# A change to a kernel

A Trainium2 kernel in raw Bass. Each change is traced through the code before it is run; then its result is given, and at the end why.

## The inputs

From the reference program:

~~~python
D_MODEL = 1024
BATCH = 1
SEQ = 512
DEPTH = 2
CHUNK = 64
N_META = 16
EPS = 1e-6
NEG = -1e30
D_FF = 2816
MIX_A = D_MODEL // 2
CONV_W = 3
B_HEADS = 8
B_KV_HEADS = 2
B_GROUP = B_HEADS // B_KV_HEADS
B_HEAD_DIM = 64
WINDOW = 128
WINDOW_CHUNKS = WINDOW // CHUNK
N_BUCKETS = 32
MAX_DIST = 128
POOL_WIDTH = D_MODEL // 2
POOL_GROUPS = 4
POOL_GROUP_DIM = POOL_WIDTH // POOL_GROUPS
POOL_WINDOWS = (2, 4, 8, 16)
M_HEADS = 4
M_HEAD_DIM = 128
M_WIDTH = M_HEADS * M_HEAD_DIM
N_EVEN = (DEPTH + 1) // 2
N_ODD = DEPTH // 2
EV_IN = 3 * MIX_A + B_HEADS * B_HEAD_DIM + 2 * B_KV_HEADS * B_HEAD_DIM
EV_CAT = MIX_A + B_HEADS * B_HEAD_DIM
OD_IN = POOL_WIDTH + 4 * M_WIDTH + 2 * M_HEADS
OD_CAT = POOL_WIDTH + M_WIDTH
kernel_name = 'hybrid_conv_swa_pool_mlstm_macaron'
_drawn_inputs = setup_inputs
def setup_inputs(seed: int = 0) -> dict:
    key = jax.random.key(seed)
    ks = jax.random.split(key, 17)
    f32 = jnp.float32
    def nrm(k, shape, s):
        return jax.random.normal(k, shape, f32) * s
    x = nrm(ks[0], (BATCH, SEQ, D_MODEL), 1.0)
    meta_tokens = nrm(ks[1], (N_META, D_MODEL), 1.0)
    rel_bias = nrm(ks[2], (N_BUCKETS, B_HEADS), 0.3)
    norm_gains = 1.0 + nrm(ks[3], (DEPTH, 3, D_MODEL), 0.02)
    final_norm = 1.0 + nrm(ks[4], (D_MODEL,), 0.02)
    ffn_w_gate = nrm(ks[5], (DEPTH, 2, D_MODEL, D_FF), D_MODEL ** -0.5)
    ffn_w_up = nrm(ks[6], (DEPTH, 2, D_MODEL, D_FF), D_MODEL ** -0.5)
    ffn_w_down = nrm(ks[7], (DEPTH, 2, D_FF, D_MODEL), D_FF ** -0.5)
    ev_w_in = nrm(ks[8], (N_EVEN, D_MODEL, EV_IN), D_MODEL ** -0.5)
    ev_conv_w = nrm(ks[9], (N_EVEN, CONV_W, MIX_A), CONV_W ** -0.5)
    ev_sinks = nrm(ks[10], (N_EVEN, B_HEADS), 0.5)
    ev_w_out = nrm(ks[11], (N_EVEN, EV_CAT, D_MODEL), EV_CAT ** -0.5)
    od_w_in = nrm(ks[12], (N_ODD, D_MODEL, OD_IN), D_MODEL ** -0.5)
    f_bias = jnp.broadcast_to(jnp.linspace(3.0, 6.0, M_HEADS, dtype=f32), (N_ODD, M_HEADS))
    od_b_gates = jnp.concatenate([jnp.zeros((N_ODD, M_HEADS), f32), f_bias], axis=-1) \
        + nrm(ks[13], (N_ODD, 2 * M_HEADS), 0.1)
    od_pool_w = nrm(ks[14], (N_ODD, POOL_GROUPS, POOL_GROUP_DIM, POOL_GROUP_DIM), POOL_GROUP_DIM ** -0.5)
    od_pool_scale = 0.5 + nrm(ks[15], (N_ODD, POOL_WIDTH), 0.05)
    od_w_out = nrm(ks[16], (N_ODD, OD_CAT, D_MODEL), OD_CAT ** -0.5)
    return {'x': x, 'meta_tokens': meta_tokens, 'rel_bias': rel_bias, 'norm_gains': norm_gains,
            'final_norm': final_norm, 'ffn_w_gate': ffn_w_gate, 'ffn_w_up': ffn_w_up, 'ffn_w_down': ffn_w_down,
            'ev_w_in': ev_w_in, 'ev_conv_w': ev_conv_w, 'ev_sinks': ev_sinks, 'ev_w_out': ev_w_out,
            'od_w_in': od_w_in, 'od_b_gates': od_b_gates, 'od_pool_w': od_pool_w,
            'od_pool_scale': od_pool_scale, 'od_w_out': od_w_out}
def setup_inputs(seed=0):
    import zlib
    import numpy as np
    out = dict(_drawn_inputs(seed))
    spreads = {}
    factors = {'final_norm': 2.871, 'ev_sinks': 8.0, 'od_pool_scale': 3.196}
    for name, (base, spread) in spreads.items():
        noise = np.random.default_rng([zlib.crc32(name.encode()), seed]).standard_normal(out[name].shape)
        drawn = base * np.exp(spread * noise) if base else spread * noise
        out[name] = __import__('jax').numpy.asarray(drawn.astype(out[name].dtype))
    for name, factor in factors.items():
        out[name] = (out[name] * factor).astype(out[name].dtype)
    return out
~~~

## The kernel

This version passes the check below. Parts that the changes do not touch are left out, as marked.

~~~python
import concourse.bass as bass
from concourse import mybir
from contextlib import ExitStack
F32 = mybir.dt.float32
F32R = mybir.dt.float32r
ALU = mybir.AluOpType
ACT = mybir.ActivationFunctionType
AX = mybir.AxisListType
P = 128
D_MODEL = 1024
D_FF = 2816
N_META = 16
# ... lines 13 to 16 left out
KT = D_MODEL // P
FT = D_FF // P
HALF = L // 2
BACK = 256
FRONT = L - BACK
RING = 4
CW = 8 * P
CHUNKS_UP = 2 * FT
# ... lines 25 to 54 left out
for _q in range(4):
    for _p in range(3):
        _first = len(JOBS)
        if (_q, _p) != (0, 0):
            JOBS += [(_q, _p, "up", _j) for _j in range(PASS_F[_p] // 2)]
# ... lines 60 to 159 left out
def tiles_before(tile, slot=None):
    slot = acc_slot(tile) if slot is None else slot
    return max([u + 1 for u in range(tile) if acc_slot(u) == slot], default=0)
HD = 64
TABLE = 320
REL0 = 191
KEYS = 208
GROUPS = [(None, 0)] + [(b, hh) for b in range(4) for hh in range(2)]
MH = 4
MC = 4
M_SCALE = float(P) ** -0.5
POOL_WINDOWS = (2, 4, 8, 16)
OD_ORDER = [("gates", 0), ("q", 0), ("q", 1), ("k", 0), ("v", 0), ("k", 1), ("v", 1), ("p", 0), ("p", 1),
            ("k", 2), ("v", 2), ("q", 2), ("k", 3), ("v", 3), ("q", 3), ("p", 2), ("p", 3),
            ("o", 0), ("o", 1), ("o", 2), ("o", 3)]
# ... lines 175 to 180 stand in the diff
def head_slot_keys(b):
    if b is None:
        return N_META, 0, 0
    if b == 0:
        return N_META, P, N_META
    return N_META, 3 * HD, N_META + HD * (2 * b - 1)
def trunk(nc, x_dram, gains, w_gu, w_dn, ev_in, ev_out, od_in, od_out, conv_w, sinks, rel_bias, gate_b, pool_w,
          pool_scale, ident_in, onehot_in, causal_in, sel_in, out):
    table_dram = nc.dram_tensor("bias_table", [P, 8, TABLE], F32, kind="Internal").ap()
    with ExitStack() as ctx:
        def sb(name, shape, dt=F32):
            return ctx.enter_context(nc.sbuf_tensor(name, shape, dt))
        def sem(name):
            return ctx.enter_context(nc.semaphore(name))
        x = sb("x", [P, KT, L])
# ... lines 196 to 203 left out
        rms = sb("rms", [P, L])
        gate = sb("gate", [P, L])
        ss = sb("ss", [P, L])
# ... lines 207 to 210 left out
        sq = sb("sq", [P, L])
        up = sb("up", [P, L])
# ... lines 213 to 217 left out
        ones = sb("ones", [P, P])
        ident = sb("ident", [P, P])
# ... lines 220 to 243 left out
        def arena(base, end):
            at = [base]
            def place(name, shape, dt=F32):
# ... lines 247 to 249 left out
                t = nc.alloc_sbuf_tensor_at(name, shape, dt, offset=at[0])
                at[0] += (size + 31) // 32 * 32
                assert at[0] <= end, name
# ... lines 253 to 304 left out
        cols = sb("cols", [P, 12, MH])
# ... lines 306 to 310 left out
        gates, f_abs, gates_low = sq, ss, up
        pool_u, pool_d = gate, (up[:, :], spare[:, 2, 0:L])
        o_sig, y_mem = ss, sq
        psum = ctx.enter_context(nc.psum_tensor("psum", [P, 8, 512], F32))
        x_in = [sem(f"x_in{j}") for j in range(KT)]
        gains_in, table_in, const_in = sem("gains_in"), sem("table_in"), sem("const_in")
        half_in, half_high, half_low = sem("half_in"), sem("half_high"), sem("half_low")
        raw_in = [sem(f"raw_in{j}") for j in range(RING + 1)]
        table_out, bias_in, odd_in, stored = sem("table_out"), sem("bias_in"), sem("odd_in"), sem("stored")
        ones_set = sem("ones_set")
        table_done, table_ready = sem("table_done"), sem("table_ready")
        wh_ready, wl_ready, chunk_done = sem("wh_ready"), sem("wl_ready"), sem("chunk_done")
        acc_free = sem("acc_free")
        xh_ready, xl_ready = sem("xh_ready"), sem("xl_ready")
        sq_ready, ss_ready, ss_zero, up_squares = sem("sq_ready"), sem("ss_ready"), sem("ss_zero"), sem("up_squares")
        ss_high, ss_low = sem("ss_high"), sem("ss_low")
        stat_done, root_ready, rms_ready = sem("stat_done"), sem("root_ready"), sem("rms_ready")
# ... lines 328 to 333 stand in the diff
        s_done, s_used, top_ready, exp_ready = sem("s_done"), sem("s_used"), sem("top_ready"), sem("exp_ready")
        probs_ready, pt_done, pt_ready = sem("probs_ready"), sem("pt_done"), sem("pt_ready")
        pv_done, at_h, at_l = sem("pv_done"), sem("at_h"), sem("at_l")
        z_ready, conv_ready, cv_h, cv_l = sem("z_ready"), sem("conv_ready"), sem("cv_h"), sem("cv_l")
        gates_ready, softplus_ready, rows_ready, rowexp_ready = sem("gates_ready"), sem("softplus_ready"), sem("rows_ready"), sem("rowexp_ready")
        cols_done, cols_ready = sem("cols_done"), sem("cols_ready")
        rows_zero, rows_high, rows_low, sel_ready = sem("rows_zero"), sem("rows_high"), sem("rows_low"), sem("sel_ready")
        tok_done, tok_ready, kw_ready = sem("tok_done"), sem("tok_ready"), sem("kw_ready")
        spread_done, darg_ready, decay_ready, qw_ready = sem("spread_done"), sem("darg_ready"), sem("decay_ready"), sem("qw_ready")
        h_turned, v_ones, vmeta_ready, kv_done = sem("h_turned"), sem("v_ones"), sem("vmeta_ready"), sem("kv_done")
        sd_ready, state_ready, num_done, outcome, h_ready = sem("sd_ready"), sem("state_ready"), sem("num_done"), sem("outcome"), sem("h_ready")
        pool_ready, pool_done, po_h, po_l = sem("pool_ready"), sem("pool_done"), sem("po_h"), sem("po_l")
        sig_ready, yd_ready, yd_h, yd_l = sem("sig_ready"), sem("yd_ready"), sem("yd_h"), sem("yd_l")
        a11_high, s3_high, s2_high = sem("a11_high"), sem("s3_high"), sem("s2_high")
        s1_high, s4_high, a22_high = sem("s1_high"), sem("s4_high"), sem("a22_high")
        s3_added, s1_added, s2_sum, s4_sum = sem("s3_added"), sem("s1_added"), sem("s2_sum"), sem("s4_sum")
# ... lines 350 to 371 left out
        def width(real):
            return BACK if real else HALF
        def std_product(f):
            return up2 if f == STD_F - 1 else up[:, :]
# ... lines 376 to 383 left out
        def back(slot, part):
            return psum[:, 2 * slot + 1, BACK * part:BACK * (part + 1)]
# ... lines 386 to 388 left out
            return ss_parts[:, part, :]
        def gain(v, m):
            return g_sb[:, bass.ds(KT * v + m, 1)]
        def quarter(t, slot, g):
            if is_down(g):
                return t[:, slot, :].rearrange("p (s c) -> p s c", s=2)[:, :, 0:reach(g) * P]
            return t[:, slot, :]
        def raw_quarter(kind, g):
            return quarter(raw, raw_slot(kind, g), g)
        def weights_of(q, g, i, k):
            _, p, _, d = JOBS[g]
            if is_down(g):
                c0 = (PASS_F0[p] + reach(g) * k) * P
                return w_dn[q * KT + 2 * d + 4 * i:q * KT + 2 * d + 4 * i + 2, :, c0:c0 + reach(g) * P].rearrange("s p c -> p s c")
            at = q * CHUNKS_UP + 2 * group_f(g)[i]
# ... lines 404 to 409 stand in the diff
            return xs, m
        def folded(f, j, part, real):
            return hf[:, j, HIDDEN_AT[f], part, 0:width(real)]
        def unfolded(f, j, real):
            return hw[:, j, HIDDEN_AT[f], 1, 0:width(real)]
        def real_from(name):
            return name == "od_out" or name[:4] == "ffn3"
        def store(queue, first, count, a, b):
            dst = out[first:first + count, :, a - N_META:b - N_META].rearrange("m p t -> p m t")
            queue.dma_start(dst, x[:, first:first + count, a:b]).then_inc(stored, 16)
        @block.sync
        def _(sp):
            def freed(key):
                before = RAW_BEFORE[key]
                if before is None:
# ... lines 425 to 441 left out
            def load(n, src, cols=CW):
                slot = n % RING
                freed(n)
                sp.dma_start(raw[:, slot, 0:cols], src).then_inc(raw_in[slot], 16)
# ... lines 446 to 508 left out
            for dst, src in ((ident[:, :], ident_in), (sink_sb[:, :], sinks), (conv_sb[:, :], conv_w),
# ... lines 510 to 546 left out
            a, b = ENDS[0]
            sp.wait_ge(out_ready, 4)
# ... lines 549 to 551 left out
            sp.wait_ge(out_ready, 6)
            store(sp, 6, 2, a, b)
            a, b = ENDS[1]
            for first, count, ready in ((0, 2, 2), (2, 2, 4), (6, 2, 6)):
                sp.wait_ge(out_ready, 6 + ready)
# ... lines 557 to 559 left out
        def _(act):
# ... lines 561 to 575 left out
            def warm(function):
                at = warmed[0]
                warmed[0] += 1
                act.wait_ge(ones_set, 1)
                act.activation(root_warm[:, at:at + 1], ones[:, 0:1], function)
# ... lines 581 to 635 left out
            def split_x(v, m, to):
                parts_of, at = to(m)
                act.activation(parts_of[:, at, 0, :], x[:, m, :], ACT.Copy, scale=gain(v, m)).then_inc(xh_ready, 1)
            def gained(v, m, real):
                at = B11 if m < 4 else B21
                act.activation(ff[:, at:at + 2, m % 4, 0:width(real)], halves(x[:, m, :], real), ACT.Copy,
                               scale=gain(v, m)).then_inc(xg_ready, 1)
            def first_forms(q, j, real):
# ... lines 644 to 646 left out
                act.activation(ff[:, T2, j, 0:w], ff[:, T1, j, 0:w], ACT.Copy, scale=-1.0).then_inc(t1_negative, 1)
# ... lines 648 to 651 left out
            def square(v, i, m, real=False):
# ... lines 653 to 655 left out
                act.activation(sq[:, lo:L], x[:, m, lo:L], ACT.Square).then_inc(sq_ready, 1)
            def high_sum(v):
                act.wait_ge(ss_ready, KT * (v + 1))
                act.activation(ss_part(0), ss[:, :], ACT.Copy).then_inc(ss_high, 1)
            def root(v, real=False):
                act.wait_ge(stat_done, v + 1)
                act.activation(two(rms[:, :], real), acc(3, real), ACT.Sqrt, scale=1.0 / D_MODEL,
                               bias=eps_sb[:, 0:1]).then_inc(root_ready, 1)
            def pair_root(v, real):
                act.wait_ge(stat_done, v + 1)
                for h in range(2):
                    last = act.activation(halves(rms, real)[:, h, :], psum[:, 4 * h + 3, 0:width(real)], ACT.Sqrt,
                                          scale=1.0 / D_MODEL, bias=eps_sb[:, 0:1])
                last.then_inc(root_ready, 1)
# ... lines 670 to 691 left out
            def p7_copy(n, real):
                to = halves((up2 if n % 2 else gate2), real)[:, 1, :]
                act.wait_ge(p7_done, n + 1)
                act.activation(to, psum[:, 4 * (n % 2) + 3, 0:width(real)], ACT.Copy, scale=-1.0).then_inc(p7_out, 1)
            def u_negative(n, real):
                to = halves((up2 if n % 2 else gate2), real)[:, 0, :]
                act.wait_ge(p6_done, n + 1)
                act.activation(to, psum[:, 4 * (n % 2) + 2, 0:width(real)], ACT.Copy, scale=-1.0).then_inc(u_out, 1)
            def hidden_high(g, real, b):
# ... lines 701 to 705 left out
                else:
                    act.wait_ge(a_out, 2 * g + 2)
                    act.activation(hs[:, k, 0, lo:L], up[:, lo:L], ACT.Copy).then_inc(hidden_highs, 1)
            def fold_a_highs(g, real):
                j = JOBS[g][3]
                act.wait_ge(a_out, 2 * g + 2)
                act.activation(folded(B11, j, 0, real), halves(up, real)[:, 0, :], ACT.Copy)
# ... lines 713 to 991 left out
            def down(q, p):
# ... lines 993 to 998 left out
                if last:
                    warm(ACT.Sqrt)
                for i in range(KT):
# ... lines 1002 to 1005 left out
                    if x_next and i == 7:
                        warm(ACT.Sqrt)
                    if not real:
                        act.wait_ge(chunk_done, n + 2 * i + 2)
                        act.wait_ge(acc_free, t + i)
                        act.activation(spare[:, 2, 0:BACK], back(i % 4, 1), ACT.Copy).then_inc(down_back, 1)
# ... lines 1012 to 1019 left out
                    elif last and i < KT - 1:
# ... lines 1021 to 1023 left out
                        act.activation(xm, xm, ACT.Copy, scale=gain(6, i)).then_inc(x_gained, 1)
# ... lines 1025 to 1048 left out
            def out_tiles(name, q):
                n, t, g, real = CHUNK[name], TILE[name], ENTERED[q], real_from(name)
                for i in range(KT):
                    if i == 7:
                        warm(ACT.Sqrt)
# ... lines 1054 to 1086 left out
            warm(ACT.Sqrt)
            act.wait_ge(ss_zero, 1)
            for m in range(KT):
                if m >= 2:
                    act.wait_ge(ss_ready, m - 1)
                act.activation((sq, up)[m % 2][:, :], x[:, m, :], ACT.Square).then_inc(sq_ready, 1)
# ... lines 1093 to 1198 left out
            for s in range(OD_TILES):
                next_high(CHUNK["od_in"] + s)
                if s == 1:
# ... lines 1202 to 1206 left out
                    act.activation(f, f, ACT.Exp, scale=-1.0).then_inc(act_step, 1)
                    act.wait_ge(act_step, 2)
                    act.activation(f, f, ACT.Ln, bias=1.0).then_inc(softplus_ready, 1)
                if s == 5:
                    act.wait_ge(rows_ready, 1)
                    for c in range(MC):
                        t0 = N_META + P * c
                        last = act.activation(r_w[:, t0:t0 + P], r_m[:, t0:t0 + P], ACT.Exp, scale=-1.0,
# ... lines 1215 to 1219 left out
                    act.activation(r_b[:, N_META:L], r_b[:, N_META:L], ACT.Exp, scale=-1.0).then_inc(rowexp_ready, 1)
                    act.wait_ge(rows_zero, 1)
                    act.activation(row_parts[0:MH, 0, :], r_m[:, N_META:L], ACT.Copy, scale=-1.0)
# ... lines 1223 to 1244 left out
                if s in POOL_SLOT:
                    g = POOL_SLOT.index(s)
                    act.wait_ge(pool_done, g + 1)
                    act.activation(hs[:, g, 0, N_META:L], psum[:, POOL_BANK[g], :], ACT.Copy,
                                   scale=pools_sb[:, g:g + 1]).then_inc(po_h, 1)
                if s >= 17:
                    h = s - 17
                    act.wait_ge(acc_free, TILE["od_in"] + s + 1)
                    act.activation(o_sig[:, N_META:L], o_sig[:, N_META:L], ACT.Sigmoid).then_inc(sig_ready, 1)
                    act.wait_ge(yd_ready, h + 1)
                    act.activation(hs[:, 4 + h, 0, N_META:L], y_mem[:, N_META:L], ACT.Copy).then_inc(yd_h, 1)
            out_tiles("od_out", 3)
            groups(3)
            down(3, 2)
            for h, (a, b) in enumerate(ENDS):
# ... lines 1260 to 1269 stand in the diff
        def _(pool):
            steps = [0]
            def link(ins):
                steps[0] += 1
                ins.then_inc(pool_step, 1)
                pool.wait_ge(pool_step, steps[0])
            def clear_ss(v):
                if v:
                    pool.wait_ge(stat_done, v)
                pool.memset(ss[:, :], 0.0).then_inc(ss_zero, 1)
                pool.wait_ge(ss_zero, v + 1)
            def accumulate_s3(g):
                slot = raw_slot("s3", g)
                pool.wait_ge(raw_in[slot], RAW_COUNT["s3", g])
                pool.dma_start(landing("s3", g), weights_of(JOBS[g][0], g, 1, 0), accum_op=ALU.add).then_inc(s3_added, 16)
# ... lines 1285 to 1322 left out
            for s in range(OD_TILES):
# ... lines 1324 to 1327 left out
                if s in A2_SLOT:
# ... lines 1329 to 1331 left out
                    for c in range(3):
                        pool.tensor_scalar(k_w[:, c, :], k_tok[:, c, :], cols[:, 4 + c, h:h + 1], None, ALU.mult)
                    pool.tensor_scalar(k_w[0:N_META, 3, :], k_tok[0:N_META, 3, :], cols[0:N_META, 7, h:h + 1],
                                       None, ALU.mult).then_inc(kw_ready, 1)
                if OD_ORDER[s][0] == "p":
                    g = OD_ORDER[s][1]
                    w = POOL_WINDOWS[g]
                    pool.wait_ge(acc_free, TILE["od_in"] + s + 1)
                    src, lo = pool_u[:, :], 1
                    for r in range(g + 1):
                        dst = spare[:, r % 2, 0:L]
                        link(pool.tensor_tensor(dst[:, lo:L], src[:, lo:L], src[:, lo - (1 << r):L - (1 << r)], ALU.add))
                        src, lo = dst, lo + (2 << r)
                    if g >= 2:
                        pool.wait_ge(pool_done, g - 1)
                    d = pool_d[g % 2]
                    link(pool.tensor_scalar(d[:, N_META:L], src[:, N_META:L], 1.0 / w, None, ALU.mult))
                    pool.tensor_tensor(d[:, N_META:L], d[:, N_META:L], pool_u[:, N_META:L],
                                       ALU.subtract).then_inc(pool_ready, 1)
            pool.wait_ge(yd_l, 4)
            clear_ss(5)
# ... lines 1353 to 1359 stand in the diff
        def _(dve):
            steps = [0]
            def link(ins):
                steps[0] += 1
                ins.then_inc(dve_step, 1)
                dve.wait_ge(dve_step, steps[0])
            def low(n):
                slot = n % RING
                dve.wait_ge(wh_ready, n + 1)
                for name in ENTRY.values():
                    if n == CHUNK[name] + 2:
                        dve.wait_ge(p5_done, 2 * groups_before_chunk(n))
                w = chunk_cols(n)
                dve.tensor_tensor(wl[:, slot, 0:w], raw[:, slot, 0:w], f32(wh[:, ring_high(n), 0:w]), ALU.subtract).then_inc(wl_ready, 1)
            def low_gates(n):
# ... lines 1375 to 1429 left out
            def add_square(v, i, real=False):
                lo = N_META if real else 0
                dve.wait_ge(sq_ready, i + (KT * v + 1))
                dve.tensor_tensor(ss[:, lo:L], ss[:, lo:L], sq[:, lo:L], ALU.add).then_inc(ss_ready, 1)
                dve.wait_ge(ss_ready, i + (KT * v + 1))
            def low_sum(v):
                dve.wait_ge(ss_high, SPLIT[v] + 1)
                dve.tensor_tensor(ss_part(1), ss[:, :], f32(ss_part(0)), ALU.subtract).then_inc(ss_low, 1)
            def low_x(v, m, to):
                dve.wait_ge(xh_ready, m + (KT * SPLIT[v] + 1))
                parts_of, at = to(m)
                dve.scalar_tensor_tensor(out=parts_of[:, at, 1, :], in0=x[:, m, :], scalar=gain(v, m),
                                         in1=f32(parts_of[:, at, 0, :]), op0=ALU.mult, op1=ALU.subtract).then_inc(xl_ready, 1)
# ... lines 1443 to 1478 left out
            def norm(v, real=False):
                dve.wait_ge(root_ready, v + 1)
                lo = N_META if real else 0
                dve.reciprocal(rms[:, lo:L], rms[:, lo:L]).then_inc(rms_ready, 1)
                dve.wait_ge(rms_ready, v + 1)
            def scaled(dst, slot, real=False):
                return dve.tensor_tensor(dst, acc(slot, real), two(rms[:, :], real), ALU.mult)
# ... lines 1486 to 1490 left out
            def down_residual(m, slot):
                downs[0] += 1
                dve.scalar_tensor_tensor(out=gate[:, 0:FRONT], in0=front(slot), scalar=0.5, in1=rms[:, 0:FRONT],
                                         op0=ALU.mult, op1=ALU.mult)
                dve.wait_ge(down_back, downs[0])
                link(dve.tensor_tensor(gate[:, FRONT:L], back(slot, 0), spare[:, 2, 0:BACK], ALU.add))
                link(dve.scalar_tensor_tensor(out=gate[:, FRONT:L], in0=gate[:, FRONT:L], scalar=0.5, in1=rms[:, FRONT:L],
                                              op0=ALU.mult, op1=ALU.mult))
                return dve.tensor_tensor(x[:, m, :], x[:, m, :], gate[:, :], ALU.add)
            def real_residual(m, slot):
                link(dve.scalar_tensor_tensor(out=gate[:, N_META:L], in0=acc(slot, True), scalar=0.5, in1=rms[:, N_META:L],
# ... lines 1502 to 1505 left out
            def c22(n, real):
# ... lines 1507 to 1509 left out
                if leads(g):
                    u = halves((up2 if n % 2 else gate2), real)[:, 0, :]
                    bank = psum[:, 4 * (n % 2) + 1, 0:width(real)]
                    dve.wait_ge(u_out, n + 1)
                    dve.wait_ge(p5_done, n + 1)
                    link(dve.tensor_tensor(bank, bank, u, ALU.subtract))
# ... lines 1516 to 1523 left out
            def gate_a_out(g, real):
                dve.wait_ge(p3_done, 2 * g + 1)
                dve.tensor_tensor(halves(gate, real), rows_a(0, real), halves(rms, real), ALU.mult).then_inc(a_out, 1)
            rooted = {}
            def gate_a_root(g, real):
                lo = N_META if real else 0
                dve.wait_ge(silu_done, 2 * ups_before(g) + 1)
                dve.tensor_tensor(gate[:, lo:L], gate[:, lo:L], rms[:, lo:L], ALU.mult).then_inc(dve_step, 1)
                steps[0] += 1
                rooted["a", g] = steps[0]
            def up_a_out(g, real):
                dve.wait_ge(p3_done, 2 * g + 2)
                if folds(g):
                    dve.wait_ge(dve_step, rooted["a", g])
                    dve.scalar_tensor_tensor(out=halves(up, real), in0=rows_a(4, real), scalar=0.5, in1=halves(gate, real),
                                             op0=ALU.mult, op1=ALU.mult).then_inc(a_out, 1)
                else:
                    dve.wait_ge(silu_done, 2 * ups_before(g) + 1)
                    dve.tensor_tensor(halves(up, real), rows_a(4, real), halves(gate, real), ALU.mult).then_inc(a_out, 1)
            def gate_b_scale(g, real):
                lo = N_META if real else 0
                dve.wait_ge(c21_out, 2 * g + 1)
                dve.tensor_tensor(gate2[:, lo:L], gate2[:, lo:L], rms[:, lo:L], ALU.mult).then_inc(b_scaled, 1)
            def gate_b_root(g, real):
                lo = N_META if real else 0
                dve.wait_ge(silu_done, 2 * ups_before(g) + 2)
                dve.tensor_tensor(gate2[:, lo:L], gate2[:, lo:L], rms[:, lo:L], ALU.mult).then_inc(dve_step, 1)
# ... lines 1551 to 1570 left out
            def hidden_low(g, real, b):
# ... lines 1572 to 1577 left out
                else:
                    dve.wait_ge(hidden_highs, count + 1)
                    source = up
                dve.tensor_tensor(hs[:, k, 1, lo:L], source[:, lo:L], f32(hs[:, k, 0, lo:L]), ALU.subtract).then_inc(hl_ready, 1)
            def fold_first(g, real):
                j = JOBS[g][3]
                dve.wait_ge(a_out, 2 * g + 2)
                dve.tensor_tensor(unfolded(T1, j, real), halves(up, real)[:, 0, :], halves(up, real)[:, 1, :],
                                  ALU.subtract).then_inc(fold_summed, 1)
            def fold_a_lows(g, real):
                j = JOBS[g][3]
                dve.wait_ge(fold_high, 2 * turned_before(g) + 1)
                dve.tensor_tensor(folded(B11, j, 1, real), halves(up, real)[:, 0, :], f32(folded(B11, j, 0, real)), ALU.subtract)
                dve.tensor_tensor(folded(T1, j, 1, real), unfolded(T1, j, real), f32(folded(T1, j, 0, real)),
                                  ALU.subtract).then_inc(fold_low, 1)
            def fold_others(g, real):
                j, count = JOBS[g][3], 4 * turned_before(g)
                dve.wait_ge(b_up, ups_before(g) + 1)
                dve.tensor_tensor(unfolded(T3, j, real), halves(up2, real)[:, 1, :], halves(up, real)[:, 1, :],
                                  ALU.subtract).then_inc(fold_summed, 1)
                dve.wait_ge(fold_summed, count + 2)
                dve.scalar_tensor_tensor(out=unfolded(T2, j, real), in0=unfolded(T3, j, real), scalar=-1.0,
                                         in1=halves(up, real)[:, 0, :], op0=ALU.mult, op1=ALU.subtract).then_inc(fold_summed, 1)
# ... lines 1601 to 1952 left out
            dve.memset(ones[:, :], 1.0).then_inc(ones_set, 1)
            dve.wait_ge(ones_set, 1)
            dve.tensor_copy(ones_r[:, :], ones[:, :]).then_inc(ones_set, 1)
# ... lines 1956 to 1967 left out
            for m in range(KT):
                dve.wait_ge(sq_ready, m + 1)
                dve.tensor_tensor(ss[:, :], ss[:, :], (sq, up)[m % 2][:, :], ALU.add).then_inc(ss_ready, 1)
# ... lines 1971 to 2022 left out
            def softmax_scores(i):
# ... lines 2024 to 2046 left out
                link(dve.tensor_reduce(tp, pr, AX.X, ALU.max))
                link(dve.tensor_tensor(tp, tp, sk, ALU.max))
                link(dve.tensor_scalar(tp, tp, -1.0, None, ALU.mult))
                dve.tensor_tensor(sink_e[0:nq, i % 3, 0:nh], sk, tp, ALU.add).then_inc(top_ready, 1)
            def softmax_probs(i):
# ... lines 2052 to 2056 left out
                link(dve.tensor_tensor(tt, tt, sink_e[0:nq, i % 3, 0:nh], ALU.add))
                link(dve.reciprocal(tt, tt))
# ... lines 2059 to 2072 left out
            def conv_taps(j):
                dve.wait_ge(z_ready, j + 1)
                y = conv_x[:, :]
                link(dve.tensor_scalar(y, zbuf[:, 0:L], conv_sb[:, 3 * j:3 * j + 1], None, ALU.mult))
                for tap in (1, 2):
                    link(dve.scalar_tensor_tensor(out=y, in0=zbuf[:, tap:tap + L], scalar=conv_sb[:, 3 * j + tap:3 * j + tap + 1],
# ... lines 2079 to 2088 left out
            for s in range(EV_TILES):
# ... lines 2090 to 2104 left out
                if s == 4:
                    dve.wait_ge(bias_in, 48)
                    for e in range(8):
                        dve.tensor_scalar(bias_n[:, e, 0:N_META], ones[:, 0:N_META], rb_far[:, e:e + 1], None, ALU.mult)
                    dve.memset(bias_n[0:HD, :, KEYS - HD:KEYS], NEG)
                    dve.memset(bias_n[HD:P, :, N_META:N_META + HD], NEG)
                    link(dve.memset(bias_0[0:HD, :, N_META + HD:N_META + P], NEG))
# ... lines 2112 to 2119 left out
            def gate_biases():
                link(dve.scalar_tensor_tensor(out=gates[0:36, :], in0=gates[0:36, :], scalar=gateb_sb[0:36, 0:1],
                                              in1=gates_low[0:36, :], op0=ALU.add, op1=ALU.add))
                dve.tensor_scalar(m_prev[:, 0:1], ones[0:MH, 0:1], 0.0, None, ALU.mult).then_inc(gates_ready, 1)
            gate_spans = [(0, N_META)] + [(N_META + P * c, P) for c in range(MC)]
            def forget_sums():
                dve.wait_ge(softplus_ready, 1)
                link(dve.scalar_tensor_tensor(out=r_m[:, :], in0=gates[32:36, :], scalar=0.0, in1=f_abs[32:36, :],
                                              op0=ALU.min, op1=ALU.subtract))
                for t0, w in gate_spans:
                    last = dve.tensor_tensor_scan(r_b[:, t0:t0 + w], ones[0:MH, 0:w], r_m[:, t0:t0 + w], 0.0, ALU.mult, ALU.add)
                link(last)
                link(dve.tensor_tensor(r_a, gates[0:MH, :], r_b[:, :], ALU.subtract))
            def running_max(first, end_span):
                for c in range(first, end_span):
                    t0, w = gate_spans[c]
                    link(dve.tensor_tensor_scan(r_m[:, t0:t0 + w], r_a[:, t0:t0 + w], r_a[:, t0:t0 + w],
# ... lines 2137 to 2139 left out
                    link(dve.tensor_tensor(m_prev[:, c + 1:c + 2], r_b[:, end:end + 1], r_m[:, end:end + 1], ALU.add))
                if end_span == len(gate_spans):
                    dve.tensor_tensor(r_b[:, :], r_b[:, :], r_m[:, :], ALU.add).then_inc(rows_ready, 1)
            def decay_args(h):
                dve.wait_ge(spread_done, h + 1)
                dve.wait_ge(cols_ready, 3)
                for c in range(MC):
                    last = dve.scalar_tensor_tensor(out=decay[:, c, :], in0=psum[:, 5, P * c:P * (c + 1)],
                                                    scalar=cols[:, c, h:h + 1], in1=causal[:, :], op0=ALU.add, op1=ALU.add)
# ... lines 2149 to 2153 left out
            def scores_and_states(h):
# ... lines 2155 to 2160 left out
                kv = [psum[:, bank, at:at + P + 1] for bank in (6, 7) for at in (0, 256)]
                link(dve.tensor_copy(state[:, 0, :], kv[0]))
                for c in range(1, MC):
                    ins = dve.scalar_tensor_tensor(out=state[:, c, :], in0=state[:, c - 1, :], scalar=dec[:, c - 1:c],
                                                   in1=kv[c], op0=ALU.mult, op1=ALU.add)
                    if c < MC - 1:
                        link(ins)
                ins.then_inc(state_ready, 1)
            def memory_out(h):
                dve.wait_ge(outcome, 2 * h + 1)
                link(dve.tensor_tensor(den[:, :], den[:, :], cols[:, 8:8 + MC, h], ALU.max))
                link(dve.reciprocal(den[:, :], den[:, :]))
# ... lines 2173 to 2178 left out
            for s in range(OD_TILES):
# ... lines 2180 to 2183 left out
                if s == 0:
                    dve.tensor_tensor(two(gates_low[0:36, :]), psum[64:100, 2 * slot:2 * slot + 2, 0:HALF],
                                      two(rms[64:100, :]), ALU.mult)
                    dve.tensor_tensor(two(gates[0:36, :]), psum[0:36, 2 * slot:2 * slot + 2, 0:HALF], two(rms[0:36, :]),
                                      ALU.mult).then_inc(acc_free, 1)
                    dve.wait_ge(acc_free, t + 1)
                elif kind in "kvq":
                    if g >= 2:
                        dve.wait_ge(kv_done, g - 1)
                    if kind == "q":
                        dve.tensor_tensor(mqT[:, g % 2, :], acc(slot, True), rms[:, N_META:L], ALU.mult).then_inc(acc_free, 1)
# ... lines 2195 to 2220 left out
                if s == COLS_SLOT:
                    dve.wait_ge(odd_in, 48)
                    dve.wait_ge(cols_done, 1)
                    flat = cols[:, :, :].rearrange("p c h -> p (c h)")
# ... lines 2225 to 2237 left out
                                             in1=f32(hs[:, g, 0, N_META:L]), op0=ALU.mult, op1=ALU.subtract).then_inc(po_l, 1)
                if s >= 17:
                    h = s - 17
                    dve.wait_ge(sig_ready, h + 1)
                    dve.wait_ge(outcome, 2 * h + 2)
                    dve.tensor_tensor(y_mem[:, N_META:L], o_sig[:, N_META:L], h_mem[:, h, :], ALU.mult).then_inc(yd_ready, 1)
                    dve.wait_ge(yd_h, h + 1)
                    dve.tensor_tensor(hs[:, 4 + h, 1, N_META:L], y_mem[:, N_META:L], f32(hs[:, 4 + h, 0, N_META:L]),
                                      ALU.subtract).then_inc(yd_l, 1)
            out_tiles("od_out", 3)
            groups(3)
            down(3, 2)
            def last_residual(h):
                a, b = ENDS[h]
                dve.wait_ge(end_done, h + 1)
# ... lines 2253 to 2271 stand in the diff
                                         op0=ALU.mult, op1=ALU.mult).then_inc(out_ready, 1)
            last_residual(0)
# ... lines 2274 to 2281 stand in the diff
        @block.tensor
        def _(pe):
            def passes(outs, slot, col, both, k, start, stop, beside=False, at=None):
                w = slice(col * P, (col + 1) * P)
                at = k if at is None else at
                high, low = wh[:, 3 + slot, w], wl[:, slot, w]
                steps = ((high, 0), (high, 1)) if beside else ((high, 0), (high, 1), (low, 0))
                for p, (weights, part) in enumerate(steps):
                    for dst, tok in outs:
                        last = pe.matmul(dst, weights, both[:, at, part, tok],
                                         start=start and p == 0, stop=stop and p == len(steps) - 1)
                return last
            def ffn_passes(acc_at, slot, col, both, k, start, stop):
                w = slice(col * P, (col + 1) * P)
                a, b = front(acc_at), slice(FRONT, L)
# ... lines 2297 to 2302 left out
            def from_x(n, tile, v=None, real=False, first=False, between=None, wide=False, beside=False, both=late):
# ... lines 2304 to 2309 left out
                for k in range(KT):
# ... lines 2311 to 2316 left out
                    parts_of, at = both(k)
                    last = passes(outs, n % RING, k, parts_of, k, k == 0, k == KT - 1, beside, at)
                last.then_inc(chunk_done, 1)
            def sums(v, slot, real=False):
# ... lines 2321 to 2325 left out
                last.then_inc(stat_done, 1)
# ... lines 2327 to 2329 left out
            def pair_sums(v, real):
# ... lines 2331 to 2334 left out
                lo, w = (N_META, BACK) if real else (0, HALF)
                for h in range(2):
                    last = pe.matmul(psum[:, 4 * h + 3, 0:w], ones[:, :], ss[:, lo + w * h:lo + w * (h + 1)], start=True, stop=True)
                last.then_inc(stat_done, 1)
            def product(g, kind, s, x_form, bank, start, real, q=None, js=None):
# ... lines 2340 to 2342 left out
                for j in range(count) if js is None else js:
# ... lines 2344 to 2352 left out
                    cols = slice(512 * s + P * j, 512 * s + P * (j + 1))
                    pe.matmul(psum[:, bank, 0:w], wh[:, slot, cols], high_x, start=start and j == 0, stop=False,
                              skip_group_check=True)
                    pe.matmul(psum[:, bank, 0:w], wh[:, slot, cols], low_x, start=False, stop=False, skip_group_check=True)
                    last = pe.matmul(psum[:, bank, 0:w], left[:, left_slot, cols], high_x, start=False, stop=j == count - 1,
# ... lines 2358 to 2376 left out
            def p7(n, real, q=None, js=None):
# ... lines 2378 to 2380 left out
                if enters(g) and JOBS[g][0]:
                    pe.wait_ge(root_ready, V_FFN[JOBS[g][0]] + 1)
# ... lines 2383 to 2695 left out
            for _ in range(10):
                pe.matmul(psum[:, 7, 0:P], ones[:, :], ones[:, :], start=True, stop=True)
            for c in range(2 * STD_F):
                free(c)
                if c == 3:
                    pe.wait_ge(root_ready, 1)
# ... lines 2702 to 2708 left out
            def v_transposes():
                pe.wait_ge(acc_free, TILE["ev_in"] + 6)
                pe.wait_ge(far_ready, 1)
                for b in range(4):
                    t0 = N_META + P * b
                    pe.transpose(psum[:, 6, P * b:P * (b + 1)], vT[:, t0:t0 + P], ident[:, :])
                for b in range(3):
                    pe.transpose(psum[0:80, 7, P * b:P * (b + 1)], far_src[:, b, :], ident[:, :])
                pe.transpose(psum[0:N_META, 7, 3 * P:4 * P], vT[:, 0:N_META], ident[:, :]).then_inc(vt_done, 1)
            def scores(i):
# ... lines 2719 to 2732 left out
                for e in (0, 2, 1, 3):
# ... lines 2734 to 2736 left out
                    at = 256 * (e % 2)
                    last = pe.matmul(psum[:, 4 + half, at:at + (N_META + P if b == 0 else KEYS)],
                                     qT[rows, tile, N_META + P * b:N_META + P * (b + 1)], keys, start=True, stop=True)
                last.then_inc(s_done, 1)
            def transpose_probs(i):
# ... lines 2742 to 2747 left out
                if b is None:
                    for e in range(8):
                        last = pe.transpose(psum[0:N_META, 7, N_META * e:N_META * (e + 1)],
                                            probs[0:N_META, i % 3, N_META * e:N_META * (e + 1)], ident[0:N_META, 0:N_META])
# ... lines 2752 to 2755 left out
                for e in range(4):
                    pr = probs[:, i % 3, e * nk:(e + 1) * nk]
                    pe.transpose(psum[0:far, 7, P * e:P * (e + 1)], pr[:, 0:far], ident[:, :])
                    last = pe.transpose(psum[:, 6, P * e:P * (e + 1)], pr[:, far:nk], ident[:, :])
# ... lines 2760 to 2785 left out
            for s in range(EV_TILES):
                t = TILE["ev_in"] + s
                free(t)
                if s == 3:
                    pe.wait_ge(root_ready, 2)
# ... lines 2791 to 2811 left out
            def turn_columns():
                pe.wait_ge(rowexp_ready, 1)
                pe.wait_ge(acc_free, TILE["od_in"] + 4)
                for c in range(MC):
                    t0 = N_META + P * c
                    pe.transpose(psum[:, 5, MH * c:MH * (c + 1)], r_a[:, t0:t0 + P], ident[0:MH, 0:MH])
                    if c < 3:
                        pe.transpose(psum[:, 5, MH * (4 + c):MH * (5 + c)], r_ws[:, t0:t0 + P], ident[0:MH, 0:MH])
                    pe.transpose(psum[:, 5, MH * (8 + c):MH * (9 + c)], r_b[:, t0:t0 + P], ident[0:MH, 0:MH])
                pe.transpose(psum[0:N_META, 5, MH * 7:MH * 8], r_ws[:, 0:N_META], ident[0:MH, 0:MH]).then_inc(cols_done, 1)
            def token_major(h):
# ... lines 2823 to 2831 left out
                for c in range(3):
                    t0 = N_META + P * c
                    pe.transpose(psum[:, 4, P * c:P * (c + 1)], mkT[:, j, t0:t0 + P], ident[:, :])
                pe.transpose(psum[0:N_META, 4, 3 * P:4 * P], mkT[:, j, 0:N_META], ident[:, :])
                for c in range(4):
                    t0 = N_META + P * c
                    last = pe.transpose(psum[:, 7, P * c:P * (c + 1)], mvT[:, j, t0:t0 + P], ident[:, :])
                last.then_inc(tok_done, 1)
            def spread(h):
# ... lines 2841 to 2846 left out
                for j, bank in enumerate((5, 6)):
                    pe.matmul(psum[:, bank, :], sel[:, h, :], row_parts[:, j, :], start=True, stop=True)
                pe.transpose(psum[0:N_META, 7, 0:P], mvT[:, h % 2, 0:N_META], ident[:, :]).then_inc(spread_done, 1)
            def scores_and_updates(h):
# ... lines 2851 to 2860 left out
                for c, (kc, vc, rows) in enumerate(((3, 4, N_META), (0, 0, P), (1, 1, P), (2, 2, P))):
                    bank, at = 6 + c // 2, 256 * (c % 2)
                    last = pe.matmul(psum[:, bank, at:at + P + 1], k_w[0:rows, kc, :], v_tok[0:rows, vc, :],
# ... lines 2864 to 2872 left out
            def turn_back(h):
# ... lines 2874 to 2878 left out
                for c in range(MC):
                    last = pe.transpose(psum[:, 4, P * c:P * (c + 1)], h_tok[:, c, :], ident[:, :])
# ... lines 2881 to 2889 left out
            for s in range(OD_TILES):
                t = TILE["od_in"] + s
                free(t)
                if s == 3:
                    pe.wait_ge(root_ready, 5)
# ... lines 2895 to 2904 left out
                    token_major(A_SLOT.index(s))
                if s == COLS_SLOT:
                    turn_columns()
                if s in D_SLOT:
                    turn_back(D_SLOT.index(s))
                if s in A2_SLOT:
                    spread(A2_SLOT.index(s))
                if s in B_SLOT:
                    scores_and_updates(B_SLOT.index(s))
            def odd_ready(k):
                if k < 4:
                    pe.wait_ge(po_l, k + 1)
                else:
                    pe.wait_ge(yd_l, k - 3)
            for m in range(KT):
# ... lines 2920 to 2925 stand in the diff
                for part in range(2):
                    n = CHUNKS - 2 + part
                    pe.wait_ge(wl_ready, n + 1)
# ... lines 2929 to 2943 stand in the diff
    import numpy as np
    import concourse.bacc as bacc
    from concourse.bass_utils import run_bass_kernel_spmd
    f = np.float32
    def tiles(w):
        k, m = w.shape
        return np.ascontiguousarray(w.reshape(k // P, P, m // P, P).transpose(2, 1, 0, 3).reshape(m // P, P, k))
    def columns(v):
        return v.reshape(-1, P).T
    x_t = np.concatenate([np.asarray(meta_tokens), np.asarray(x)[0]], axis=0).T.reshape(KT, P, L).transpose(1, 0, 2)
    gains = np.concatenate([columns(np.asarray(norm_gains).reshape(-1)), columns(np.asarray(final_norm))], axis=1)
    gate_up = np.stack([np.asarray(ffn_w_gate), np.asarray(ffn_w_up)], axis=2)
    gate_up = gate_up.reshape(4, 2, KT, P, FT, P).transpose(0, 4, 1, 3, 2, 5).reshape(4 * CHUNKS_UP, P, CW)
    down = np.asarray(ffn_w_down).reshape(4, FT, P, KT, P).transpose(0, 3, 2, 1, 4).reshape(4 * KT, P, D_FF)
    pair = [h for t in range(4) for h in (t, t + 4)]
# ... lines 2959 to 2967 left out
    gate_w = np.zeros((D_MODEL, P), f)
    gate_w[:, 0:MH], gate_w[:, 32:32 + MH] = w[:, 2560:2564], w[:, 2564:2568]
    at = {"p": 0, "q": 512, "k": 1024, "v": 1536, "o": 2048}
    od_cols = [at[kind] + P * j + tile_cols for kind, j in OD_ORDER[1:]]
# ... lines 2972 to 2984 left out
    data = {
# ... lines 2986 to 2991 left out
        "ident": np.eye(P, dtype=f), "onehot": onehot, "causal": causal, "sel": sel,
# ... lines 2993 to 3003 left out
    return np.ascontiguousarray(y.reshape(D_MODEL, SEQ).T)[None]
~~~

## The check

Each version is built for the chip and then run in the instruction-level simulator with its race detector on. The run must end, and the outputs must be finite and agree with the reference within bounds. A version can fail by a data race, a semaphore race, a deadlock, NaN or inf, wrong values, a read of memory that it has not written, or a refusal by the build. The simulator fills memory that was never written with NaN and refuses most reads of bytes that still belong to an earlier tile.

## Change 1, to the kernel above

~~~diff
--- before.py
+++ after.py
@@ -175,6 +175,7 @@
 A_SLOT, A2_SLOT, B_SLOT, C_SLOT, D_SLOT = (6, 9, 12, 15), (7, 10, 13, 16), (8, 11, 14, 17), (9, 12, 15, 18), (10, 13, 16, 19)
 COLS_SLOT = 6
 ENDS = ((N_META, N_META + BACK), (N_META + BACK, L))
+SUM_BANK = (0, 4)
 POOL_SLOT, POOL_BANK = (11, 14, 17, 19), (4, 4, 4, 7)
 def head_place(hh_i, e):
     return 2 * (hh_i + e // 4) + e % 2, e // 2 % 2
@@ -328,6 +329,7 @@
         silu_ready, hh_ready, hl_ready = sem("silu_ready"), sem("hh_ready"), sem("hl_ready")
         end_done, end_x, x_gained = sem("end_done"), sem("end_x"), sem("x_gained")
         out_ready, final_pool, rms_copied = sem("out_ready"), sem("final_pool"), sem("rms_copied")
+        root_spread = sem("root_spread")
         act_step, dve_step, pool_step = sem("act_step"), sem("dve_step"), sem("pool_step")
         far_ready, vt_done, vt_ready = sem("far_ready"), sem("vt_done"), sem("vt_ready")
         band_ready = sem("band_ready")
@@ -404,6 +406,8 @@
             return w_gu[at:at + 2, :, 512 * k:512 * k + 512].rearrange("s p c -> p s c")
         def landing(kind, g):
             return raw[:, raw_slot(kind, g), :].rearrange("p (s c) -> p s c", s=2)[:, :, 0:reach(g) * P]
+        def token_roots(h):
+            return cols[:, h, 0:2]
         def early(m):
             return (xs0_first, m) if m < X0_FIRST else (xs0, m - X0_FIRST)
         def late(m):
@@ -1260,10 +1264,10 @@
                 act.wait_ge(end_x, h + 1)
                 act.activation(up[:, a:b], x[:, KT - 1, a:b], ACT.Square).then_inc(up_squares, 1)
                 act.wait_ge(stat_done, 7 + h)
-                act.activation(rms[:, a:b], psum[:, h, 0:BACK], ACT.Sqrt, scale=1.0 / D_MODEL,
+                act.activation(token_roots(h), psum[:, SUM_BANK[h]:SUM_BANK[h] + 2, 0], ACT.Sqrt, scale=1.0 / D_MODEL,
                                bias=eps_sb[:, 0:1]).then_inc(root_ready, 1)
-                act.wait_ge(rms_ready, 7 + h)
-                act.activation(psum[:, 2 + h, 0:BACK], rms[:, a:b], ACT.Copy).then_inc(rms_copied, 1)
+                act.wait_ge(root_spread, h + 1)
+                act.activation(rms[:, a:b], psum[:, 2 + h, 0:BACK], ACT.Copy).then_inc(rms_copied, 1)
             act.wait_ge(final_pool, 4)
             store(act, 4, 2, a, b)
         @block.gpsimd
@@ -1353,7 +1357,7 @@
             groups(3)
             pool.wait_ge(x_gained, KT - 1)
             for h, (a, b) in enumerate(ENDS):
-                pool.wait_ge(rms_ready, 7 + h)
+                pool.wait_ge(rms_copied, h + 1)
                 for m in (4, 5):
                     pool.tensor_tensor(x[:, m, a:b], x[:, m, a:b], rms[:, a:b], ALU.mult).then_inc(final_pool, 1)
         @block.vector
@@ -2253,19 +2257,23 @@
                 link(dve.scalar_tensor_tensor(out=gate[:, a:b], in0=psum[:, 6 + h, 0:BACK], scalar=0.5, in1=rms[:, a:b],
                                               op0=ALU.mult, op1=ALU.mult))
                 dve.tensor_tensor(x[:, KT - 1, a:b], x[:, KT - 1, a:b], gate[:, a:b], ALU.add).then_inc(end_x, 1)
+            def root_columns(h):
+                a, b = ENDS[h]
+                dve.wait_ge(root_ready, 7 + h)
+                link(dve.reciprocal(token_roots(h), token_roots(h)))
+                for c in range(2):
+                    last = dve.tensor_scalar(sq[:, a + P * c:a + P * (c + 1)], ident[:, :], token_roots(h)[:, c:c + 1],
+                                             None, ALU.mult)
+                last.then_inc(rms_ready, 1)
             def last_norm(h):
                 a, b = ENDS[h]
-                dve.wait_ge(root_ready, 7 + h)
-                dve.reciprocal(rms[:, a:b], rms[:, a:b]).then_inc(rms_ready, 1)
-                dve.wait_ge(rms_ready, 7 + h)
+                dve.wait_ge(root_spread, h + 1)
                 dve.wait_ge(x_gained, KT - 1)
-                dve.tensor_tensor(x[:, 0, a:b], x[:, 0, a:b], rms[:, a:b], ALU.mult).then_inc(out_ready, 1)
-                dve.wait_ge(rms_copied, h + 1)
-                for m in (1, 2, 3):
+                for m in (0, 1, 2, 3):
                     dve.tensor_tensor(x[:, m, a:b], x[:, m, a:b], psum[:, 2 + h, 0:BACK], ALU.mult).then_inc(out_ready, 1)
             def last_tiles(h):
                 a, b = ENDS[h]
-                dve.wait_ge(rms_copied, h + 1)
+                dve.wait_ge(root_spread, h + 1)
                 dve.wait_ge(end_x, h + 1)
                 dve.tensor_tensor(x[:, 6, a:b], x[:, 6, a:b], psum[:, 2 + h, 0:BACK], ALU.mult).then_inc(out_ready, 1)
                 dve.scalar_tensor_tensor(out=x[:, 7, a:b], in0=x[:, 7, a:b], scalar=gain(6, 7), in1=psum[:, 2 + h, 0:BACK],
@@ -2274,8 +2282,10 @@
             dve.wait_ge(up_squares, 1)
             dve.tensor_tensor(ss[:, ENDS[0][0]:ENDS[0][1]], ss[:, ENDS[0][0]:ENDS[0][1]], up[:, ENDS[0][0]:ENDS[0][1]],
                               ALU.add).then_inc(ss_ready, 1)
+            root_columns(0)
+            last_residual(1)
             last_norm(0)
-            last_residual(1)
+            root_columns(1)
             last_tiles(0)
             last_norm(1)
             last_tiles(1)
@@ -2920,6 +2930,18 @@
                 mixed("od_out", m, odd_ready, real=True)
             groups(3)
             down(3, 2)
+            def token_sums(h, squares, start, stop):
+                for c in range(2):
+                    at = ENDS[h][0] + P * c
+                    last = pe.matmul(psum[:, SUM_BANK[h] + c, 0:1], squares[:, at:at + P], ones[:, 0:1],
+                                     start=start, stop=stop)
+                return last
+            def spread_root(h):
+                pe.wait_ge(rms_ready, 7 + h)
+                for c in range(2):
+                    at = ENDS[h][0] + P * c
+                    last = pe.matmul(psum[:, 2 + h, P * c:P * (c + 1)], ones[:, :], sq[:, at:at + P], start=True, stop=True)
+                last.then_inc(root_spread, 1)
             free(TILES - 1)
             wide = PASS_F[2] // 2
             for h, (a, b) in enumerate(ENDS):
@@ -2929,15 +2951,16 @@
                     for k in range(wide * part, wide * (part + 1)):
                         if h == 1 and k == 5:
                             pe.wait_ge(ss_ready, KT * 7)
-                            pe.matmul(psum[:, 0, 0:BACK], ones[:, :], ss[:, ENDS[0][0]:ENDS[0][1]],
-                                      start=True, stop=True).then_inc(stat_done, 1)
-                            pe.matmul(psum[:, 1, 0:BACK], ones[:, :], ss[:, a:b], start=True, stop=False)
+                            token_sums(0, ss, True, True).then_inc(stat_done, 1)
+                            token_sums(1, ss, True, False)
+                        if h == 1 and k == 9:
+                            spread_root(0)
                         last = passes([(psum[:, 6 + h, 0:BACK], slice(a, b))], n % RING, k - wide * part, hs, k,
                                       k == 0, k == 2 * wide - 1)
                 last.then_inc(end_done, 1)
             pe.wait_ge(up_squares, 2)
-            pe.matmul(psum[:, 1, 0:BACK], ones[:, :], up[:, ENDS[1][0]:ENDS[1][1]],
-                      start=False, stop=True).then_inc(stat_done, 1)
+            token_sums(1, up, False, True).then_inc(stat_done, 1)
+            spread_root(1)
 def kernel(x, meta_tokens, rel_bias, norm_gains, final_norm, ffn_w_gate, ffn_w_up, ffn_w_down, ev_w_in, ev_conv_w,
            ev_sinks, ev_w_out, od_w_in, od_b_gates, od_pool_w, od_pool_scale, od_w_out):
     import math
~~~

### Trace

1. Hunks in order.
 - `SUM_BANK = (0, 4)`: banks 0,1 for h=0 and 4,5 for h=1.
 - New semaphore `root_spread`.
 - `token_roots(h)` names `cols[:, h, 0:2]`.
 - ACT: Sqrt now goes from two PSUM columns into `cols`; it then waits `root_spread` and copies bank 2+h into `rms`.
 - Pool: waits `rms_copied` instead of `rms_ready`.
 - DVE: new `root_columns` (reciprocal, two scaled identities into `sq`, `rms_ready`). `last_norm` takes m=0..3 from bank 2+h. `last_tiles` waits `root_spread`. The call order changes.
 - PE: `token_sums` and `spread_root`; the first sums sit at k==5, the first spread at k==9, and the second of each at the tail.

2. Arithmetic and shapes. L is 528, so ENDS is (16,272) and (272,528), each two blocks of 128 tokens. `token_sums` has stationary `squares[:, at:at+P]` [128,128] and moving `ones[:, 0:1]` [128,1]. A matmul gives lhsT.T @ rhs, so out[token,0] is the sum over channels of one partition set. `ss` already holds the sum over tiles. ACT reads `psum[:, 0:2, 0]`, shape [128,2] with a 512-element step, and writes [128,2]. The partitions come from dim 0 on both sides. Legal, and the values are sqrt(sum/D+eps) per token.

3. Spread. `sq[:, block] = ident * token_roots(h)[:, c:c+1]` has r[k] on the diagonal. With stationary `ones`, out[m,n] = sum over k of diag[k,n] = r[n] on every partition. Block c goes to columns 128c to 128c+127 of bank 2+h, which is what `psum[:, 2 + h, 0:BACK]` needs. The second `start=True` clears the bits of the bank, not the data of block 0 (the Trainium skill, PSUM page), and neither block accumulates later. Correct values.

4. Accumulation for h=1. `token_sums(1, ss, True, False)` starts bank 4 and bank 5 separately. After it PE writes bank 7 (`6 + h`) and bank 2. Neither clears bits in 4 or 5, so `token_sums(1, up, False, True)` adds onto both. Had both columns shared a bank, the second start would have cleared the first group's bits; each column has its own.

5. Are banks 0, 1, 4 and 5 free at k==5? Tile 6 of the last down pass lies in slot 2, in bank 4 of that slot's banks 4,5. PE waits `ss_ready` at 56. Of that, 48 comes from v=0..5, 7 from the squares of tiles 0..6, and the last from DVE's `up` addition. The square of tile 6 needs its residual, so DVE has read slot 2 by then. Slots 0 and 1 (tiles 4, 5) are earlier still. The same wait frees banks 2,3 for the spreads.

6. Bank use while PE continues. ACT reads banks 0,1 after `stat_done` 7, while PE writes 4,5, then 7, then 2. No write meets that read. At h=1 ACT reads 4,5 and PE waits for `rms_ready` 8 before bank 3. The old layout would have put h=1's first sum into bank 1 under ACT's read; 4 avoids it.

7. `cols`: it is made by `sb(...)`, not in the arena. Its readers are `decay_args`, `memory_out` and Pool's `k_w`. Pool increments `kw_ready` and the heads feed `yd_l` and `od_out`, long before `stat_done` 7. ACT writes it before `root_ready` and DVE reads it after. The reciprocal is linked before the two scalar reads, which matters because a same-engine scalar read can be stale. `link` closes that.

8. `sq` and `rms`. The last `sq` reader, `add_square` for tile 6, precedes `root_columns(0)` in DVE order, and the printed end code squares into `up`. PE reads `sq` after `rms_ready` 7+h. ACT overwrites `rms[16:272]` after `root_spread` 1, which follows `last_residual(0)` through `rms_ready`. `last_residual(1)` reads `rms[272:528]`, a disjoint range. ACT writes that range only after `root_spread` 2, behind `root_columns(1)`. Pool reads after `rms_copied` h+1.

9. Deadlock walk.
 - PE finishes h=0: `end_done` 1.
 - DVE residual: `end_x` 1. ACT squares: `up_squares` 1. DVE adds: `ss_ready` 56.
 - PE k=5: `stat_done` 7. ACT: `root_ready` 7. DVE: `rms_ready` 7.
 - PE k=9: `root_spread` 1. ACT copies. PE finishes: `end_done` 2.
 - DVE `last_residual(1)`: `end_x` 2. ACT: `up_squares` 2. PE: `stat_done` 8. ACT: `root_ready` 8.
 - DVE does `last_norm(0)`, then `root_columns(1)`: `rms_ready` 8, and PE gives `root_spread` 2.

 `last_norm(0)` needs only `root_spread` 1 and `x_gained` 7. No cycle.

10. Does k reach 9? k runs to 2*wide-1, with `wide = PASS_F[2] // 2`. `PASS_F` is in omitted lines. Three passes cover 22 tiles. Down jobs fit two spans of `reach(g) * P` in a 1024-column slot, so reach is at most 4, which limits folded passes to 8. A split like 6, 6, 10 gives wide=5 and k=9 as the last trip; 8 in the last pass would give k up to 7, no `spread_root(0)`, and a hang on ACT and DVE. The old constant 5 is the first k of part 1 when wide is 5, which suits 10. The deciding line is left out, so some risk stays.

11. Counts. `last_norm(0)` gives `out_ready` 4, `last_tiles(0)` 6, `last_norm(1)` 10, `last_tiles(1)` 12. SP waits 4, 6, 8, 10, 12 and the x tiles match. `final_pool` is unchanged.

12. Bank 2+h readers. After `root_spread` h+1, ACT copies bank 2+h to `rms`, and DVE reads the same bank in `last_norm(h)`. DVE no longer waits `rms_copied`. Does anything order the two? For h=0 DVE does `last_residual(1)` first, which waits PE and not ACT's copy. For h=1 both can start at `root_spread` 2. The Trainium skill (PSUM page) says ScalarE-read against VectorE-read on one bank and quadrant collides on silicon. Both accesses only read, so the bytes cannot differ by order; a detector that looks for a write among the pair stays silent. Whether this check flags read against read is not shown.

13. `last_tiles(h)` overwrites `x[:, 7, a:b]` after ACT's square. For h=0 `up_squares` 1 was waited; for h=1 `root_ready` 8 follows the square in ACT order. Closed.

14. Weighing. Values, counts, write-before-read and semaphore order all close on printed lines. The riskiest new access is the unordered pair of reads of bank 2+h, which conflicts on silicon but contains no write. Its write is closed by `root_spread`. Second is the unseen `PASS_F[2]`, where a missing k==9 would hang. The forecast is a pass, with a bank conflict report as the main alternative.

Verdict before the run: it passes the check (chance of passing: 66 in 100).

### Result

The version failed with a data race.

~~~text
PsumBankConflict: PSUM bank conflict (core 0): DVE READ(psum) and the earlier Activation READ(psum) both use PSUM bank 2, partitions 0-31, and nothing orders them: the earlier instruction is Activation instruction #1528 and engine DVE is only synchronized with Activation instructions through #1527.
Prior Instruction I-4869 : ACT Activation wait:S[root_spread]>=1 out=[dt.float32@rms_set+16:[[528, 128], [1, 256]]] in=[dt.float32@psum_set+1024:[[4096, 128], [1, 256]], 0, 1, 0] func=ActivationFunctionType.Copy  update:S[rms_copied]++1
Current Instruction I-9726 : DVE TensorTensor wait:S[x_gained]>=7 out=[dt.float32@x_set+16:[[4224, 128], [1, 256]]] in=[dt.float32@x_set+16:[[4224, 128], [1, 256]], dt.float32@psum_set+1024:[[4096, 128], [1, 256]]] op=AluOpType.mult  update:S[out_ready]++1
~~~

## Trying a fix

Step 12 found it: Activation instruction #1528, the `rms_copied` copy, and I-9726, the m=0 multiply in `last_norm(0)`, both read bank 2. DVE needs `rms_copied` h + 1 before its first bank read; each `last_tiles(h)` follows `last_norm(h)` and inherits that order, for bank 3 too.

~~~diff
--- before.py
+++ after.py
@@ -2269,4 +2269,5 @@
                 a, b = ENDS[h]
                 dve.wait_ge(root_spread, h + 1)
+                dve.wait_ge(rms_copied, h + 1)
                 dve.wait_ge(x_gained, KT - 1)
                 for m in (0, 1, 2, 3):
~~~

Each ACT copy now completes before DVE reads bank 2 + h. The copy needs only `root_spread` h + 1, whose PE and DVE steps precede the new wait, so no cycle appears: `last_residual(1)` and `root_columns(h)` come before `last_norm(h)`. DVE passing `root_spread` 1 shows that k reaches 9. The remaining risk is a fault in the tail of h=1, which the first report could hide; its printed orders and banks close. Chance of passing: 91 in 100.

The patched version passed the check.

The run confirms that `dve.wait_ge(rms_copied, h + 1)` in `last_norm` ends the report and brings no deadlock; the patched version was not run on a chip. It cures the fault. It gives up the overlap of ACT's copy with DVE's reads of bank 2+h, the m=0 multiply included. `dve.wait_ge(root_spread, h + 1)` in front of it is now implied, as is the same wait in `last_tiles`.

## Why change 1 failed

The rule comes from the message and from the Trainium skill's PSUM page: two engines that access one bank and quadrant conflict when nothing orders them, reads against reads included. The kernel before the change held DVE's bank reads behind `rms_copied`, and its m=0 multiply used `rms`. By that page a chip is harmed when the two overlap: `PSUM_COLLISION`, status 1004, and mostly wrong data for the readers. Whether they overlap on a chip was not run.

The trace in hindsight. Step 12 found the exact pair and the removed `rms_copied` wait, and cited the skill's warning. Its inference that "the bytes cannot differ by order" misses the case where the two reads overlap, in which the page says that colliding readers mostly get wrong data. Its next clause, "a detector that looks for a write among the pair stays silent", rests on an assumption about the checker. The check as printed does not say how it treats two reads, but the page names read against read as a conflict, so the finding should have decided the verdict. Step 14 ranked it as a mere alternative.

Step 6's remark on the old layout holds for the new two-bank sums kept at the spacing of one bank per h. In the old kernel itself ACT read bank 0 alone while PE summed into bank 1.

Step 10 suspected that k==9 might never come. The failing run already had DVE past `root_spread` 1, and the patched version keeps `if h == 1 and k == 9:` and passes, so that was no fault.

To carry over. When ScalarE and VectorE both read one PSUM bank on a shared quadrant and no chain of waits orders the two reads, treat them as a conflict, even though neither writes. A common wait on a PE increment orders both reads after PE, but not one after the other.
